# A change to a kernel

A Trainium2 kernel in Tile. Each change is traced through the code before it is run; then its result is given, and at the end why.

## The inputs

From the reference program:

~~~python
D_MODEL = 1024
BATCH = 1
SEQ = 512
DEPTH = 2
CHUNK = 64
HEAD_DIM = 64
ATT_HEADS = 6
ATT_WIDTH = ATT_HEADS * HEAD_DIM
ATT_LEFT_CHUNKS = 8
ATT_BAND = (ATT_LEFT_CHUNKS + 1) * CHUNK
REL_CLIP = 128
CONV_WIDTH = D_MODEL // 4
CONV_KERNEL = 31
RET_HEADS = 6
RET_WIDTH = RET_HEADS * HEAD_DIM
D_MIX = ATT_WIDTH + CONV_WIDTH + RET_WIDTH
D_IN = 3 * ATT_WIDTH + 2 * CONV_WIDTH + 4 * RET_WIDTH
SPLITS = (ATT_WIDTH, 2 * ATT_WIDTH, 3 * ATT_WIDTH,
          3 * ATT_WIDTH + 2 * CONV_WIDTH,
          3 * ATT_WIDTH + 2 * CONV_WIDTH + RET_WIDTH,
          3 * ATT_WIDTH + 2 * CONV_WIDTH + 2 * RET_WIDTH,
          3 * ATT_WIDTH + 2 * CONV_WIDTH + 3 * RET_WIDTH)
D_FF = 4 * D_MODEL
ROPE_BASE = 10000.0
EPS = 1e-6
NEG_INF = -1e30
MLA_HEADS = 6
MLA_NOPE = 64
MLA_ROPE = 32
MLA_V = 64
MLA_Q_LORA = 256
MLA_KV_LORA = 128
NSA_HEADS = 6
NSA_KV_HEADS = 2
NSA_GROUP = NSA_HEADS // NSA_KV_HEADS
NSA_BRANCHES = 3
CMP_LEN = 32
CMP_STRIDE = 16
CMP_HIDDEN = 128
def setup_inputs(seed=0):
    out = dict(first_inputs(seed))
    for name, value in second_inputs(seed + 1).items():
        if name != "x":
            out[name + "_2"] = value
    return out
def setup_inputs(seed=0):
    import zlib
    import numpy as np
    out = dict(_drawn_inputs(seed))
    spreads = {}
    factors = {'norm_mlp_pre': 2.995,
     'norm_mlp_post': 3.146,
     'conv_ln_g': 3.345,
     'conv_ln_b': 3.552,
     'ffn1_norm_2': 8.0,
     'mix_norm_2': 8.0,
     'mla_q_norm_2': 8.0,
     'mla_kv_norm_2': 8.0,
     'nsa_gate_bias_2': 8.0,
     'nsa_cmp_pos_k_2': 8.0,
     'nsa_cmp_w1_k_2': 3.269,
     'nsa_cmp_w2_k_2': 3.128,
     'nsa_cmp_pos_v_2': 14.96,
     'ffn2_norm_2': 8.0,
     'final_norm_2': 8.167}
    for name, (base, spread) in spreads.items():
        noise = np.random.default_rng([zlib.crc32(name.encode()), seed]).standard_normal(out[name].shape)
        drawn = base * np.exp(spread * noise) if base else spread * noise
        out[name] = __import__('jax').numpy.asarray(drawn.astype(out[name].dtype))
    for name, factor in factors.items():
        out[name] = (out[name] * factor).astype(out[name].dtype)
    return out
~~~

## The kernel

This version passes the check below. Parts that the changes do not touch are left out, as marked.

~~~python
from contextlib import ExitStack, contextmanager
import numpy as np
import concourse.bacc as bacc
import concourse.bass as bass
import concourse.tile as tile
from concourse import mybir
from concourse.bass_utils import run_bass_kernel_spmd
from concourse.masks import make_identity
F32 = mybir.dt.float32
F32R = mybir.dt.float32r
I32 = mybir.dt.int32
AF = mybir.ActivationFunctionType
ALU = mybir.AluOpType
AX = mybir.AxisListType
PSUM = bass.MemoryType.PSUM
T = 512
D = 1024
KD = D // 128
NEG = -1e30
EPS = 1e-6
HALVES = ((0, 256), (256, 512))
FULL = ((0, 512),)
# ... lines 23 to 30 left out
RAW_BUFS = 3
W_BUFS = 4
AHEAD = 2
WARM = 9
SLOTS = 50
MIX1 = dict(b=6, v=8, c=2)
MIX2 = dict(b=6, v=4, w=4, c=2, x=1)
FFN = dict(a=26)
BANKS = dict(d=3, s=2, t=2, o=1)
LAGS = dict(rq=(1, 0, 2, 3), rk=(2, 1, 3, 2), conv=(0, 1, 0, 1), rg=(1, 2, 2, 1), ca=(0, 2, 1, 1), cg=(0, 2, 0, 2),
# ... lines 41 to 49 left out
CONV_STEP = 2
HEAD1 = 4
HEAD2 = 2
HEAD_STEPS = 2
CHAIN = 2
FACTOR_LAG = 4
# ... lines 56 to 96 left out
    def __init__(self):
        self.chunks, self.pos, self.seq = [], {}, []
    def add(self, blocks):
        cur = None
        for key, width, src in blocks:
            if cur is None or cur[0] + width > 1024:
                cur = [0, []]
                self.chunks.append(cur)
            self.pos[key] = (len(self.chunks) - 1, cur[0], width)
            cur[1].append((cur[0], src))
            cur[0] += width
    def lin(self, name, l, kname, cols):
        self.add(((kname, l, k), len(cols), (name, l, np.arange(128 * k, 128 * k + 128), cols)) for k in range(KD))
class Blank:
    def __getattr__(self, name):
        return self
    def __call__(self, *args, **kwargs):
        return self
    __getitem__ = __enter__ = __call__
    def __exit__(self, *args):
        return False
PAIRS = [(p, h) for p in range(3) for h in range(2)]
JOBS = dict(
# ... lines 120 to 124 left out
def _order(kinds):
    todo = {k: iter(v) for k, v in JOBS.items()}
    return [(k,) + next(todo[k]) for k in kinds.split()]
# ... lines 128 to 139 left out
    def down(key, name, l, part):
        p.add((key + (l, f, o), 128, (name, l, rr(f), rr(o))) for o in range(8) for f in range(*part))
# ... lines 142 to 180 left out
def _pack_weights(chunks, inputs):
    w = np.zeros((len(chunks), 128, 1024), np.float32)
    for i, (n, parts) in enumerate(chunks):
        for off, (name, l, rows, cols) in parts:
            m = inputs[name][l]
            ok = cols >= 0
            if ok.all() and (np.diff(cols) == 1).all() and (np.diff(rows) == 1).all():
                b = m[rows[0]:rows[-1] + 1, cols[0]:cols[-1] + 1]
                w[i, :, off:off + len(cols)] = b
            else:
                for j, c in enumerate(cols):
                    if c >= 0:
                        w[i, :, off + j] = m[rows, c]
    return w
VEC = {}
def _vec_cols():
    n = 0
    def put(key, cols):
        nonlocal n
        VEC[key] = (n, cols)
        n += cols
    for l in range(2):
        for nm in ("norm_mix_pre", "norm_mix_post", "norm_mlp_pre", "norm_mlp_post"):
            put((nm, l), 8)
        put(("conv_w", l), 62)
        for nm in ("conv_b", "conv_ln_g", "conv_ln_b"):
            put((nm, l), 2)
        for nm in ("ffn1_norm_2", "mix_norm_2", "ffn2_norm_2"):
# ... lines 209 to 216 left out
NVEC = _vec_cols()
def _pack_vec(inp):
    v = np.zeros((128, NVEC), np.float32)
    def put(key, a):
        o, n = VEC[key]
        v[:, o:o + n] = a
    for l in range(2):
        for nm in ("norm_mix_pre", "norm_mix_post", "norm_mlp_pre", "norm_mlp_post",
                   "ffn1_norm_2", "mix_norm_2", "ffn2_norm_2"):
            put((nm, l), inp[nm][l].reshape(8, 128).T)
        put(("conv_w", l), inp["conv_w"][l].reshape(31, 2, 128).transpose(2, 1, 0).reshape(128, 62))
        for nm in ("conv_b", "conv_ln_g", "conv_ln_b"):
# ... lines 229 to 233 left out
        for nm in "kv":
            pe = inp[f"nsa_cmp_pos_{nm}_2"][l]
            put((f"pos_{nm}", l), np.concatenate([pe[0:16].T, pe[16:32].T], axis=0))
    o, n = VEC["final_norm_2", 0]
    v[:, o:o + n] = inp["final_norm_2"].reshape(8, 128).T
    return v
def _bias_master(rel_bias):
    p = np.arange(128)[:, None]
    c = np.arange(512)[None, :]
    idx = np.clip(p + 384 - c, -128, 128) + 128
    m = rel_bias[:, :, idx]
    m[:, :, np.broadcast_to((c >= 448) & (p < 64), idx.shape)] = NEG
    return np.ascontiguousarray(m.astype(np.float32, copy=False))
def _tables():
# ... lines 248 to 250 left out
    half = 32
# ... lines 252 to 267 left out
    def rope(rot):
        h = rot // 2
        fr = (f(500000.0) ** (-np.arange(h, dtype=f) / f(h))).astype(f)
        a = (pos[None, :] * fr[:, None]).astype(f).astype(np.float64)
        return np.concatenate([np.cos(a)] * 2, 0), np.concatenate([-np.sin(a), np.sin(a)], 0)
# ... lines 273 to 276 left out
        ns[64 * g:64 * g + 16] = s
    c, s = rope(32)
    tabs["rope"] = np.stack([nc_, ns, np.concatenate([c, s, c, s], 0)])
    q = np.arange(128)[:, None]
    k = np.arange(512)[None, :]
    tabs["causal"] = np.where(k - 384 > q, -NEG, 0.0)
    qq = np.arange(T).reshape(4, 128).T[:, :, None, None]
    b = np.arange(32)[None, None, None, :]
    ok = (16 * b + 31 <= qq) & (b < 31)
    tabs["cmpm"] = np.broadcast_to(np.where(ok, 0.0, -NEG), (128, 4, 6, 32)).reshape(128, 768)
    tabs["cmpv"] = (np.arange(T).reshape(4, 128).T >= 31).astype(f)
    return {k: np.ascontiguousarray(v, dtype=f) for k, v in tabs.items()}
CONSTS = ("ident", "one1", "m256", "m64", "tri", "neg1", "identr", "smask", "vec", "cmpv")
class Normed:
    def __init__(self, prog):
        self.hi, self.lo = ([prog.R(n) for _ in range(KD)] for n in ("hh", "hl"))
        self.rb, self.rt = prog.S(s="rb"), prog.SM("rt")
class Prog:
    def __init__(self, nc, tc, es, A, out, plan):
        self.nc, self.tc, self.A, self.out, self.plan = nc, tc, A, out, plan
        P = lambda n, b, **k: es.enter_context(tc.tile_pool(name=n, bufs=b, **k))
        self.cst = P("cst", 1)
        self.small = P("small", 24)
        self.rawp = P("raw", RAW_BUFS)
        self.wp = P("wts", W_BUFS)
        self.slots = P("s", SLOTS)
        self.dram = P("dram", 8, space=bass.MemoryType.DRAM)
        self.pools = {}
        self.ps = {t: P("ps_" + t, b, space=PSUM) for t, b in BANKS.items()}
        self.n = 0
        self.turn = 0
        self.pending, self.after = iter(()), iter(())
        self.eng = ENG0
        self.cur, self.loaded, self.live = -1, 0, {}
        self.asked, self.raws = 0, {}
        self.record = not plan.seq
        if not self.record:
            self.consts()
        else:
            self.__dict__.update(dict.fromkeys(CONSTS, nc))
            self.ones = dict.fromkeys((1024, 256, 128), nc)
    def phase(self, name, **bufs):
        es = ExitStack()
        self.pools = {t: es.enter_context(self.tc.tile_pool(name=self.nm(name + t), bufs=b)) for t, b in bufs.items()}
        return es
    def nm(self, s):
        self.n += 1
        return f"{s}_{self.n}"
    def S(self, dt=F32, s="t"):
        return self.slots.tile([128, 512], dt, tag="s", name=self.nm(s))
    def R(self, s="r"):
        return self.S(F32R, s)
    def AR(self, s="a"):
        return self.pools["a"].tile([128, 512], F32R, tag="a", name=self.nm(s))
    def big(self, dt=F32, s="big"):
        return self.pools["b"].tile([128, 1280], dt, tag="b", name=self.nm(s))
    def V(self, s="v"):
        return self.pools["v"].tile([128, 384], F32, tag="v", name=self.nm(s))
    def W(self, s="w"):
        return self.pools["w"].tile([128, 256], F32, tag="w", name=self.nm(s))
    def SM(self, s="sm"):
        return self.small.tile([128, 32], F32, tag="sm", name=self.nm(s))
    def bank(self, t, w):
        return self.ps[t].tile([128, w], F32, tag=t, name=self.nm("p" + t))
    def pd(self, w=512):
        return self.bank("d", w)
    def psc(self, w=512):
        return self.bank("s", w)
    def ptr(self, w=512):
        return self.bank("t", w)
    def po(self, w=512):
        return self.bank("o", w)
    def pf(self, w=512):
        turns = "".join(t * b for t, b in BANKS.items())
        self.turn = (self.turn + 1) % len(turns)
        return self.bank(turns[self.turn], w)
    @contextmanager
    def in_order(self, last, names):
# ... lines 355 to 360 left out
        for i in list(seen[n:]):
            if i.engine not in engines:
                continue
            if i.engine in last:
                self.tc.add_manual_dep(i, last[i.engine], mybir.DependencyInfo(
                    mybir.DependencyClass.NoSync, mybir.DependencyReason.DATA), reason="in_order")
            last[i.engine] = i.name
    def consts(self):
        nc, A = self.nc, self.A
        def c(nm, shape, dt=F32):
            return self.cst.tile(shape, dt, tag=nm, name=nm)
        self.ident = c("ident", [128, 128])
        make_identity(nc, self.ident)
        self.ones = {}
        for d in (1024, 256, 128):
            self.ones[d] = c(f"ones{d}", [128, 1])
            nc.vector.memset(self.ones[d], 1.0 / d)
        self.one1 = c("one1", [128, 1])
        nc.vector.memset(self.one1, 1.0)
        self.m256 = c("m256", [128, 128])
        nc.vector.memset(self.m256, 1.0 / 256)
        self.m64 = c("m64", [128, 128])
        nc.vector.memset(self.m64, 0.0)
        nc.vector.memset(self.m64[0:64, 0:64], 1.0 / 64)
        nc.vector.memset(self.m64[64:128, 64:128], 1.0 / 64)
        self.tri = c("tri", [128, 128], F32R)
        nc.gpsimd.memset(self.tri.bitcast(F32), -1.0)
        nc.gpsimd.affine_select(self.tri, self.tri, pattern=[[-1, 128]], compare_op=ALU.is_ge,
                                fill=0.0, base=0, channel_multiplier=1)
        self.neg1 = c("neg1", [128, 128], F32R)
        nc.gpsimd.memset(self.neg1.bitcast(F32), -1.0)
        self.identr = c("identr", [128, 128], F32R)
        nc.vector.tensor_copy(self.identr, self.ident)
        self.smask = c("smask", [128, 128], F32R)
        nc.gpsimd.memset(self.smask.bitcast(F32), NEG)
        nc.gpsimd.affine_select(self.smask, self.smask, pattern=[[-1, 128]], compare_op=ALU.is_ge,
                                fill=0.0, base=0, channel_multiplier=1)
        nc.scalar.activation(c("warm", [128, 1]), self.one1, AF.Copy)
        ps = self.po(128)
        for _ in range(WARM):
            nc.tensor.matmul(ps, self.m256, self.m256, start=True, stop=True)
        self.vec = c("vec", [128, NVEC])
        self.cmpv = c("cmpv", [128, 4])
    def late_consts(self):
        if not self.record:
            self.nc.sync.dma_start(self.cmpv, self.A["cmpv"])
    def v(self, key, l, j=0, n=1):
        o, _ = VEC[key, l]
        return self.vec[:, o + j:o + j + n]
    def chunk(self, c):
        nc, seq = self.nc, self.plan.seq
        recent = seq[max(0, self.cur + 1 - W_BUFS):self.cur + 1]
        if c not in recent:
            self.cur += 1
            if self.record:
                seq.append(c)
            assert seq[self.cur] == c
        self.fetch(self.cur + 1 + AHEAD)
        return self.live[c]
    def fetch_raw(self, end):
        seq = self.plan.seq
        while self.asked < min(end, len(seq)):
            i = seq[self.asked]
            self.asked += 1
            n = self.plan.chunks[i][0]
            raw = self.raws[i] = self.rawp.tile([128, 1024], F32, tag="raw", name=self.nm("raw"))
            self.nc.sync.dma_start(raw[:, :n], self.A["w"][i][:, :n])
    def fetch(self, end):
        nc, seq = self.nc, self.plan.seq
        while self.loaded < min(end, len(seq)):
# ... lines 431 to 435 left out
            h = self.wp.tile([128, 1024], F32R, tag="wh", name=self.nm("wh"))
            lo = self.wp.tile([128, 1024], F32R, tag="wl", name=self.nm("wl"))
            nc.scalar.activation(h[:, :n], raw[:, :n], AF.Copy)
            eng = nc.gpsimd if self.eng["wlo"] == "g" else nc.vector
            eng.tensor_tensor(lo[:, :n], raw[:, :n], h[:, :n].bitcast(F32), op=ALU.subtract)
            self.live[i] = (h, lo, raw)
    def blk(self, key):
        c, o, w = self.plan.pos[key]
        h, lo, _ = self.chunk(c)
        return h[:, o:o + w], lo[:, o:o + w]
    def blk_raw(self, key):
        c, o, w = self.plan.pos[key]
        return self.chunk(c)[2][:, o:o + w]
    def dense(self, ps, keys, rh, rl, t0=0, t1=512, first=True, last=True):
        mm, n = self.nc.tensor.matmul, len(keys)
        for j, key in enumerate(keys):
            h, lo = self.blk(key)
            mm(ps, h, rh[j][:, t0:t1], start=first and j == 0, stop=False)
            mm(ps, h, rl[j][:, t0:t1], start=False, stop=False)
            mm(ps, lo, rh[j][:, t0:t1], start=False, stop=last and j == n - 1)
    def lin(self, name, l, hd, bank=None):
        ps = (bank or self.pd)()
        self.dense(ps, [(name, l, k) for k in range(KD)], hd.hi, hd.lo)
        return ps
    def lin_tok(self, name, l, hd, width, tt, banks, sink):
        mm = self.nc.tensor.matmul
        ps = {t: b(width) for t, b in zip(tt, banks)}
# ... lines 463 to 470 left out
        def end():
            for t in tt:
                sink(t, ps[t], hd.rt[:, t:t + 1])
        return end
    def scaled(self, ps, hd, s="sc"):
        t = self.S(s=s)
        self.nc.vector.tensor_tensor(t, ps, hd.rb, op=ALU.mult)
        return t
    def open_mix(self, tok, names, l, hd, sink, halves):
        name, width = tok
        ps, ends = [self.pd() for _ in names], []
        for t0, t1 in HALVES if halves else FULL:
            ends.append(self.lin_tok(name, l, hd, width, range(t0 // 128, t1 // 128),
                                     (self.psc, self.pd) if halves and t0 == 0 else (self.psc, self.ptr) * 2, sink))
            for p, nm in zip(ps, names):
                self.dense(p[:, t0:t1], [(nm, l, k) for k in range(KD)], hd.hi, hd.lo, t0, t1)
                self.step()
            self.drain()
        for end in ends:
            end()
        return ps
    def copy(self, kind, dst, src, scale=None):
        nc, e = self.nc, self.eng[kind]
        if e == "a":
            nc.scalar.activation(dst, src, AF.Identity, scale=1.0 if scale is None else scale)
        elif scale is None:
            (nc.vector if e == "v" else nc.gpsimd).tensor_copy(dst, src)
        else:
            (nc.vector if e == "v" else nc.gpsimd).tensor_scalar(dst, src, scale, None, op0=ALU.mult)
    def hi(self, dst, src, scale=1.0):
        self.nc.scalar.activation(dst, src, AF.Copy, scale=scale)
    def lo(self, dst, src, hi, scale=None):
        if scale is None:
            self.nc.vector.tensor_tensor(dst, src, hi.bitcast(F32), op=ALU.subtract)
        else:
            self.nc.vector.scalar_tensor_tensor(dst, src, scale, hi.bitcast(F32), op0=ALU.mult, op1=ALU.subtract)
    def split(self, src, scale=None, s="sp"):
        h, l = self.R(s + "h"), self.R(s + "l")
        self.hi(h, src, 1.0 if scale is None else scale)
        self.lo(l, src, h, scale)
        return h, l
    def movings(self, src, scale=None):
        out = []
        for half in range(2):
            a, b = slice(64 * half, 64 * half + 64), slice(64 - 64 * half, 128 - 64 * half)
            m, lo = self.R("mh"), self.R("ml")
            self.nc.gpsimd.memset(lo[b].bitcast(F32), 0.0)
            self.hi(m[a], src[a], 1.0 if scale is None else scale)
            self.copy("mh", m[b], src[a], scale)
            self.lo(lo[a], src[a], m[a], scale)
            out.append((m, lo))
        return out
    def qk(self, ps, st, mv, c, stop=True):
        m, lo = mv
        self.nc.tensor.matmul(ps, st, m[:, c], start=True, stop=False)
        self.nc.tensor.matmul(ps, st, lo[:, c], start=False, stop=stop)
    def still(self, src, half, scale=None):
        a, b = slice(64 * half, 64 * half + 64), slice(64 - 64 * half, 128 - 64 * half)
        s = self.R("st")
        self.hi(s[a], src[a], 1.0 if scale is None else scale)
        self.lo(s[b], src[a], s[a], scale)
        return s
    def rstd(self, pc, n):
        nc = self.nc
        v, y, a = (self.SM(x)[:, :n] for x in "vya")
        yi = y.bitcast(I32)
        nc.vector.tensor_scalar(v, pc, EPS, None, op0=ALU.add)
        nc.vector.tensor_scalar(yi, v.bitcast(I32), 1, None, op0=ALU.logical_shift_right)
        nc.vector.tensor_scalar(yi, yi, -1, 0x5F3759DF, op0=ALU.mult, op1=ALU.add)
        for _ in range(3):
            nc.vector.tensor_tensor(a, y, y, op=ALU.mult)
            nc.vector.scalar_tensor_tensor(a, a, -0.5, v, op0=ALU.mult, op1=ALU.mult)
            nc.vector.scalar_tensor_tensor(y, a, 1.5, y, op0=ALU.add, op1=ALU.mult)
        return y
    def bcast_rows(self, y, nt, g, bank=None):
        nc = self.nc
        rb = (bank or self.ptr)(nt * 128)
        if g > 1:
            bt = self.S(s="bt")
            nc.vector.tensor_copy(
                bt[:, :nt * 128].rearrange("p (n r) -> p n r", n=nt * g),
                y.rearrange("p (n o) -> p n o", o=1).to_broadcast([128, nt * g, 128 // g]))
        for t in range(nt):
            s = slice(128 * t, 128 * t + 128)
            nc.tensor.transpose(rb[:, s], bt[:, s] if g > 1 else y[:, t:t + 1].to_broadcast([128, 128]), self.ident)
        return rb
    def mean_rstd(self, accs, d, t0=0, t1=512, bank=None):
        nc, nt = self.nc, (t1 - t0) // 128
        pc = (bank or self.ptr)(nt)
        for t in range(nt):
            for i, acc in enumerate(accs):
                nc.tensor.matmul(pc[:, t:t + 1], acc[:, t0 + 128 * t:t0 + 128 * t + 128], self.ones[d],
                                 start=i == 0, stop=i == len(accs) - 1)
        return self.rstd(pc, nt)
    def rms_bcast(self, accs, d, t0=0, t1=512, bank=None):
        return self.bcast_rows(self.mean_rstd(accs, d, t0, t1, bank), (t1 - t0) // 128, 1, bank)
    def add_sq(self, acc, x, first):
        nc = self.nc
        if first:
            nc.scalar.activation(acc, x, AF.Square)
            return
        t = self.S(s="sq")
        w = t[:, :acc.shape[-1]]
        nc.scalar.activation(w, x, AF.Square)
        nc.vector.tensor_tensor(acc, acc, w, op=ALU.add)
    def gained(self, x, g, hd, k, t0=0, t1=512):
        s, g = slice(t0, t1), g[:, k:k + 1]
        self.nc.scalar.activation(hd.hi[k][:, s], x[:, s], AF.Identity, scale=g)
        self.nc.vector.scalar_tensor_tensor(hd.lo[k][:, s], x[:, s], g, hd.hi[k][:, s].bitcast(F32),
                                            op0=ALU.mult, op1=ALU.subtract)
    def factor_parts(self, hd, accs, lag=0):
        for _ in range(lag):
            yield
        y = self.mean_rstd(accs, 1024, bank=self.po)
        self.nc.vector.tensor_copy(hd.rt[:, 0:4], y)
        yield
        yield
        self.nc.scalar.activation(hd.rb, self.bcast_rows(y, 4, 1, self.po), AF.Copy)
    def factor(self, hd, accs):
        for _ in self.factor_parts(hd, accs):
            pass
    def softmax(self, scores, master, gate=None, negated=True):
        nc = self.nc
        st = self.SM("st")
        P = self.big(s="P")
        P = [P[:, o:o + 128 * (qt + 1)] for qt, o in enumerate((0, 128, 384, 768))]
        for qt in range(4):
# ... lines 598 to 608 left out
            else:
                nc.vector.tensor_tensor_reduce(p, ps, master[:, 512 - n:512], 1.0, -3.0e38,
                                               op0=ALU.add, op1=ALU.max, accum_out=m)
                nc.vector.tensor_scalar(m, m, -1.0, None, op0=ALU.mult)
            nc.scalar.activation(p[:, :n], p[:, :n], AF.Exp, bias=m, scale=-1.0 if negated else 1.0,
                                 accum_out=st[:, 4 + qt:5 + qt])
        yield
# ... lines 616 to 622 left out
    KOFF = (0, 512, 896, 1152)
    def key_parts(self, t):
        return [t[:, o:o + 512 - 128 * kt] for kt, o in enumerate(self.KOFF)]
    def transpose_p(self, P):
        nc = self.nc
        out = self.big(s="pt")
        for kts in ((0,), (1,), (2, 3)):
            pt, o = self.ptr(), 0
            for kt in kts:
                for qt in range(kt, 4):
                    nc.tensor.transpose(pt[:, o:o + 128], P[qt][:, 128 * kt:128 * kt + 128], self.ident)
                    o += 128
            a = self.KOFF[kts[0]]
            self.copy(f"pt{kts[0]}", out[:, a:a + o], pt[:, :o])
        return self.key_parts(out)
    def pipeline(self, jobs):
        going = []
        def advance():
            for entry in list(going):
                kind, job, stage, wait = entry
                if wait:
                    entry[3] -= 1
                elif next(job, self) is self:
                    going.remove(entry)
                else:
                    entry[2:] = stage + 1, (LAGS.get(kind, ()) + (0,) * 32)[stage + 1]
        for kind, job in jobs:
            advance()
            next(job)
            going.append([kind, job, 0, (LAGS.get(kind, ()) + (0,))[0]])
        while going:
            advance()
    def pv(self, po, v, o, pts, start=True, stop=True):
        for kt in range(4):
            for i, pt in enumerate(pts):
                a = 64 * i
                self.nc.tensor.matmul(po[a:a + 64, 128 * kt:512], v[kt][:, o + a:o + a + 64], pt[kt],
                                      start=start and kt == 0, stop=stop and kt == 3, skip_group_check=True)
    def mix1(self, l, hd, halves):
        nc, A = self.nc, self.A
        mm = nc.tensor.matmul
        mix = {}
        rv, av = {}, {}
        def v_sink(dst):
            def sink(t, ps, r):
                dst[t] = self.V("v")
                self.copy("av", dst[t], ps, r)
            return sink
        def rotated(nm, p):
            ps = opened.pop(nm) if p == 0 else self.lin(("w_in", nm, p), l, hd)
            j = 2 * (nm == "rk")
            raw, sw, ct, sn = self.scaled(ps, hd), self.S(s="sw"), self.S(s="ct"), self.S(s="sn")
            for a, b in ((0, 32), (32, 0), (64, 96), (96, 64)):
                nc.sync.dma_start(sw[a:a + 32], raw[b:b + 32])
            nc.sync.dma_start(ct, A["ret"][p, j])
            nc.sync.dma_start(sn, A["ret"][p, j + 1])
            yield
            nc.vector.tensor_tensor(raw, raw, ct, op=ALU.mult)
            nc.vector.tensor_tensor(sw, sw, sn, op=ALU.mult)
            nc.vector.tensor_tensor(raw, raw, sw, op=ALU.add)
            if nm == "rq":
                rot["q", p] = self.movings(raw)
            else:
                rot["k", p] = [self.still(raw, i) for i in range(2)]
        rot, ys, pts = {}, {}, {}
        def retention(p, half):
# ... lines 689 to 699 left out
            for kt in range(4):
                nc.gpsimd.affine_select(pt[kt][:, 0:128], pt[kt][:, 0:128], pattern=[[1, 128]],
                                        compare_op=ALU.is_ge, fill=0.0, base=0, channel_multiplier=-1)
            pts[p, half] = pt
            yield
            if half == 0:
                return
            po = self.po()
            self.pv(po, rv, 128 * p, [pts.pop((p, i)) for i in range(2)])
            y = ys[p] = self.S(s="y")
            self.copy("y", y, po)
            yield
            mu = self.ptr()
            mm(mu, self.m64, y, start=True, stop=True)
            nc.vector.tensor_tensor(y, y, mu, op=ALU.subtract)
            sq = self.S(s="sq")
            nc.scalar.activation(sq, y, AF.Square)
            yield
            pc = self.ptr(8)
            for t in range(4):
                mm(pc[:, 2 * t:2 * t + 2], sq[:, 128 * t:128 * t + 128], self.m64[:, 0:128:64], start=True, stop=True)
            rb = self.bcast_rows(self.rstd(pc, 8), 4, 2)
            nc.vector.tensor_tensor(y, y, rb, op=ALU.mult)
        def gate_ret(p):
            ps = self.lin(("w_in", "rg", p), l, hd)
            g, th = self.scaled(ps, hd), self.S(s="th")
            nc.scalar.activation(th, g, AF.Tanh, scale=0.5)
            nc.vector.scalar_tensor_tensor(th, th, 1.0, g, op0=ALU.add, op1=ALU.mult)
            yield
            y = ys.pop(p)
            nc.vector.scalar_tensor_tensor(y, y, 0.5, th, op0=ALU.mult, op1=ALU.mult)
            mix[5 + p] = self.split(y, s="mr")
        th, cy = {}, {}
        def conv_gate(p):
            ps = self.lin(("w_in", "cg", p), l, hd)
            th[p] = self.scaled(ps, hd)
            nc.scalar.activation(th[p], th[p], AF.Tanh, scale=0.5)
            nc.vector.scalar_tensor_tensor(th[p], th[p], 1.0, hd.rb, op0=ALU.add, op1=ALU.mult)
            yield
        def conv_in(p):
            ps = self.lin(("w_in", "ca", p), l, hd)
            y = cy[p] = self.pools["c"].tile([128, 544], F32, tag="cy", name=self.nm("cy"))
            nc.gpsimd.memset(y[:, 0:30], 0.0)
            nc.vector.scalar_tensor_tensor(y[:, 30:542], ps, 0.5, th.pop(p), op0=ALU.mult, op1=ALU.mult)
            yield
        def conv():
# ... lines 746 to 757 left out
            yield
            mu = self.ptr()
            mm(mu, self.m256, s, start=True, stop=True)
            acc = self.S(s="acc")
            for p in range(2):
                nc.vector.tensor_tensor(cs[p], cs[p], mu, op=ALU.subtract)
                self.add_sq(acc, cs[p], p == 0)
            yield
# ... lines 766 to 780 left out
        def values():
            self.lin_tok(("w_in", "av"), l, hd, 384, range(4), (self.pd, self.pd, self.psc, self.ptr), v_sink(av))()
            yield
        aq, ak = {}, {}
        def att_q(p):
            ps = self.lin(("w_in", "aq", p), l, hd)
            ps = self.scaled(ps, hd)
            aq[p] = [self.still(ps, i, 0.125) for i in range(2)]
            yield
        def att_k(p):
            ps = self.lin(("w_in", "ak", p), l, hd)
            ak[p] = self.movings(self.scaled(ps, hd))
            yield
# ... lines 794 to 797 left out
            def scores(qt, ps):
                self.qk(ps, q[:, 128 * qt:128 * qt + 128], k, slice(0, 128 * (qt + 1)))
# ... lines 800 to 803 left out
            po = self.po()
            self.pv(po, av, 128 * p, [pts.pop((p, i)) for i in range(2)])
            mix[p] = self.split(po, s="ma")
        f = []
        def out(o):
            ps = self.pd()
            self.dense(ps, [("wo1", l, k, o) for k in WOUT1_A], [mix[k][0] for k in WOUT1_A],
                       [mix[k][1] for k in WOUT1_A])
            f.append(self.S(s="f"))
            nc.scalar.activation(f[o], ps, AF.Copy)
            yield
        opened = dict(zip(("rq", "rk"), self.open_mix((("w_in", "rv"), 384), [("w_in", "rq", 0), ("w_in", "rk", 0)],
                                                      l, hd, v_sink(rv), halves)))
        kinds = dict(rq=lambda p: rotated("rq", p), rk=lambda p: rotated("rk", p), cg=conv_gate, ca=conv_in,
                     ret=retention, conv=conv, rg=gate_ret, av=values, aq=att_q, ak=att_k, att=attention, wo=out)
        self.pipeline((job[0], kinds[job[0]](*job[1:])) for job in ORDER1)
        return mix, f
    def tail(self, keys_of, rh, rl, sink, done, halves):
        for t0, t1 in HALVES if halves else FULL:
            for i, o in enumerate(range(8) if t0 == 0 else reversed(range(8))):
                ps = self.pf(t1 - t0)
                self.dense(ps, keys_of(o), rh, rl, t0, t1)
                sink(i, o, ps, t0, t1)
                self.step()
            self.drain()
            self.pending = done(t0, t1)
        if not halves:
            self.drain()
    def step(self):
        next(self.pending, None)
    def drain(self):
        for _ in self.pending:
            pass
        self.pending, self.after = self.after, iter(())
    def post_norm1(self, xs, f, g_post, g_next, late):
        nc = self.nc
        acc, last, acc2, hd = self.S(s="acc"), self.S(s="last"), self.S(s="acc2"), Normed(self)
        def sink(i, o, ps, t0, t1):
            s = slice(t0, t1)
            nc.vector.tensor_tensor(f[o][:, s], ps, f[o][:, s], op=ALU.add)
            if i < 7:
                self.add_sq(acc[:, s], f[o][:, s], i == 0)
            else:
                nc.scalar.activation(last[:, s], f[o][:, s], AF.Square)
# ... lines 848 to 873 left out
        hd = None if final else Normed(self)
        def sink(i, o, ps, t0, t1):
            s = slice(t0, t1)
            nc.vector.scalar_tensor_tensor(xs[o][:, s], ps, scale, xs[o][:, s], op0=ALU.mult, op1=ALU.add)
            if not final:
                self.gained(xs[o], g_next, hd, o, t0, t1)
            self.add_sq(acc[:, s], xs[o][:, s], i == 0)
# ... lines 881 to 894 left out
    def ffn(self, parts, head, names, l, hd, evict, partial):
# ... lines 896 to 916 left out
        def down(i, last=False):
            fs = range(*parts[i])
            args = (lambda o: [(("d", names[0]), l, f, o) for f in fs]), [act[f][0] for f in fs], [act[f][1] for f in fs]
            if last:
                return args
            for o in range(8):
                ps = self.pf()
                self.dense(ps, args[0](o), *args[1:])
                partial(i, o, ps)
            for f in fs:
                del act[f]
        for i in range(n - 2):
            up(i), down(i)
        up(n - 2), up(n - 1), down(n - 2)
        return down(n - 1, True)
    def layer1(self, l, xs, hd, g_after, halves):
        nc = self.nc
        with self.phase("mixa", **MIX1):
            self.eng = ENG1
            mix, f = self.mix1(l, hd, halves)
            sink, done, hd = self.post_norm1(xs, f, self.v("norm_mix_post", l, 0, 8), self.v("norm_mlp_pre", l, 0, 8),
                                             True)
            self.tail(lambda o: [("wo1", l, k, o) for k in WOUT1_B], [mix[k][0] for k in WOUT1_B],
                      [mix[k][1] for k in WOUT1_B], sink, done, True)
        with self.phase("ffna", **FFN):
            self.eng = ENG0
            f = [None] * 8
            def evict(ps):
                r = self.S(s="relu")
                nc.vector.scalar_tensor_tensor(r, ps, 0.0, hd.rb, op0=ALU.max, op1=ALU.mult)
                nc.scalar.activation(r, r, AF.Square)
                h, lo = self.act("ah"), self.act("al")
                self.hi(h, r)
                self.lo(lo, r, h)
                return h, lo
            def partial(i, o, ps):
                if i == 0:
                    f[o] = self.S(s="f")
                    nc.scalar.activation(f[o], ps, AF.Copy)
                else:
                    nc.vector.tensor_tensor(f[o], ps, f[o], op=ALU.add)
            args = self.ffn(PARTS1, HEAD1, ["up"], l, hd, evict, partial)
            sink, done, after = self.post_norm1(xs, f, self.v("norm_mlp_post", l, 0, 8), g_after, False)
            self.tail(*args, sink, done, True)
        return after
    def ffn2(self, i, l, xs, hd, g_after, head, final=False):
        nc = self.nc
        def evict(pg, pu):
            g, u, th, h, lo = self.scaled(pg, hd), self.S(s="u"), self.S(s="th"), self.act("ah"), self.act("al")
            nc.vector.scalar_tensor_tensor(u, pu, 0.5, hd.rb, op0=ALU.mult, op1=ALU.mult)
            nc.scalar.activation(th, g, AF.Tanh, scale=0.5)
            nc.vector.scalar_tensor_tensor(g, th, 1.0, g, op0=ALU.add, op1=ALU.mult)
            nc.vector.tensor_tensor(g, g, u, op=ALU.mult)
            self.hi(h, g)
            self.lo(lo, g, h)
            return h, lo
        def partial(_, o, ps):
            nc.vector.scalar_tensor_tensor(xs[o], ps, 0.5, xs[o], op0=ALU.mult, op1=ALU.add)
        with self.phase("ffnb", **FFN):
            self.eng = ENG0
            args = self.ffn(PARTS2, head, [f"g{i}", f"u{i}"], l, hd, evict, partial)
            sink, done, after = self.residual2(xs, 0.5, g_after, final)
            self.tail(*args, sink, done, final)
        return after
    def mix2(self, l, hd, xs, kept):
        nc = self.nc
        mix, sv, nx, cx = {}, {}, {}, {}
        opened = {p: {} for p in range(2)}
        opened[0] = dict(zip("kq", self.open_mix((("w_in_2", "sv"), 256), [("w_in_2", "sbk", 0), ("w_in_2", "sbq", 0)],
                                                 l, hd, self.values_to(sv), False)))
        def stick_in(nm, p):
            opened[p][nm[2]] = self.lin(("w_in_2", nm, p), l, hd)
            self.stick_side(opened[p], nm[2], hd)
            yield
        def values():
            nx["v"] = {}
            self.lin_tok(("w_in_2", "nv"), l, hd, 256, range(4), (self.pd, self.pd, self.psc, self.ptr),
                         self.values_to(nx["v"]))()
            yield
        def out(o):
            if o == 0:
                for j in range(8):
                    xs[j] = self.S(s="x")
                    nc.sync.dma_start(xs[j], kept[j])
            ps = self.pd()
            self.dense(ps, [("wo2", l, k, o) for k in WOUT2_A], [mix[k][0] for k in WOUT2_A],
                       [mix[k][1] for k in WOUT2_A])
            nc.vector.tensor_tensor(xs[o], ps, xs[o], op=ALU.add)
            yield
        kinds = dict(
            st=lambda p: self.stick(hd, mix, sv, p, opened[p]), sbk=lambda p: stick_in("sbk", p),
            sbq=lambda p: stick_in("sbq", p), ckv=lambda: self.latent(l, hd, cx, "ckv"),
            cq=lambda i: self.latent(l, hd, cx, "cq", i), uv=lambda: self.mla_values(l, cx),
# ... lines 1010 to 1016 left out
        return mix
    def values_to(self, dst):
        def sink(t, ps, r):
            dst[t] = self.W("v")
            self.copy("sv", dst[t], ps, r)
        return sink
    def stick_side(self, opened, nm, hd):
        ps = self.scaled(opened[nm], hd)
        opened[nm] = [self.still(ps, half) for half in range(2)] if nm == "k" else self.movings(ps, 0.125)
    def stick(self, hd, mix, sv, p, opened):
        nc = self.nc
        mm = nc.tensor.matmul
        if p == 0:
            self.stick_side(opened, "k", hd)
            self.stick_side(opened, "q", hd)
        ks, qs = opened["k"], opened["q"]
        sp = [[self.key_parts(self.big(F32R, "sp")) for _ in "hl"] for _ in range(2)]
        def first(kt):
            n, zs = 512 - 128 * kt, []
            for half in range(2):
                ps = (self.psc, self.ptr)[half]()
                z = ps[:, :n]
                self.qk(z, ks[half][:, 128 * kt:128 * kt + 128], qs[half], slice(128 * kt, 512))
                e = self.S(s="e")[:, :n]
                i = nc.scalar.activation(e, z, AF.Abs)
                if p == 0 and kt == 3 and half == 0:
                    with self.tc.issue_after(i.ins):
                        i = nc.scalar.preload_act_table_set("natural_log_exp_and_others")
                    with self.tc.issue_after(i.ins):
                        nc.scalar.activation(e, e, AF.Exp, scale=-1.0)
                else:
                    nc.scalar.activation(e, e, AF.Exp, scale=-1.0)
                nc.scalar.activation(e, e, AF.Ln, bias=self.one1)
                nc.vector.scalar_tensor_tensor(e, z, 0.0, e, op0=ALU.max, op1=ALU.add)
                nc.gpsimd.affine_select(e[:, 0:128], e[:, 0:128], pattern=[[1, 128]], compare_op=ALU.is_gt,
                                        fill=0.0, base=0, channel_multiplier=-1)
                h, lo = sp[half][0][kt], sp[half][1][kt]
                self.copy("sph", h, e)
                self.lo(lo, e, h)
                zs.append(ps)
            return zs
        def second(kt, zs):
            n = 512 - 128 * kt
            for half, ps in enumerate(zs):
                for j in range(3, kt - 1, -1):
                    w = self.tri if j == kt else self.neg1
                    for t in sp[half]:
                        mm(ps[:, 128 * (j - kt):n], w, t[j], start=False, stop=False, skip_group_check=True)
                mm(ps[:, 0:128], self.identr, self.smask, start=False, stop=True, skip_group_check=True)
                a[kt, half] = self.S(s="a")[:, :n]
                self.last_exp = nc.scalar.activation(a[kt, half], ps[:, :n], AF.Exp)
        def third(kt):
            if kt == 3:
                a["po"] = self.po()
            po = a["po"]
            for half in range(2):
                r = slice(64 * half, 64 * half + 64)
                o = 128 * p + 64 * half
                mm(po[r, 128 * kt:512], sv[kt][:, o:o + 64], a.pop((kt, half)), start=kt == 3, stop=kt == 0,
                   skip_group_check=True)
        a, zs = {}, first(3)
        for kt in (2, 1, 0):
            yield
# ... lines 1080 to 1090 left out
    def latent(self, l, hd, cx, nm, i=None):
        nc = self.nc
        key = (nm,) if i is None else (nm, i)
        ps = self.lin(("w_in_2",) + key, l, hd)
# ... lines 1095 to 1105 left out
        out = cx[nm] = []
        for j, t in enumerate(raw):
            nc.vector.scalar_tensor_tensor(t, t, self.v(gain, l, j), rb, op0=ALU.mult, op1=ALU.mult)
            out.append(self.split(t, s="cn"))
    def misc(self, l, hd, cx):
# ... lines 1111 to 1115 left out
        ps = self.scaled(self.lin(("w_in_2", "misc"), l, hd), hd)
# ... lines 1117 to 1119 left out
        nc.vector.tensor_tensor(t2[64:96], ps[32:64], rope[32:64], op=ALU.mult)
        hb = self.SM("hb")
        nc.vector.tensor_scalar(hb[:, 0:1], self.v("nsa_gate_bias_2", l), 0.5, None, op0=ALU.mult)
        gt = self.S(s="gt")
        with self.tc.issue_after(self.last_exp.ins):
            nc.scalar.activation(gt, ps, AF.Tanh, bias=hb[:, 0:1], scale=0.5)
        nc.vector.tensor_tensor(t1[64:96], t1[64:96], t2[64:96], op=ALU.add)
        self.hi(kp[64:96], t1[64:96])
        self.lo(kpl[64:96], t1[64:96], kp[64:96])
        yield
        pgt = self.ptr()
        for t in range(4):
            s = slice(128 * t, 128 * t + 128)
            nc.tensor.transpose(pgt[:, s], gt[:, s], self.ident)
        cx["gates"] = self.pools["c"].tile([128, 4, 18], F32, tag="gates", name=self.nm("gates"))
        nc.vector.tensor_scalar(cx["gates"], pgt.rearrange("p (t c) -> p t c", t=4)[:, :, 96:114], 0.5, 0.5,
                                op0=ALU.mult, op1=ALU.add)
    def mla_values(self, l, cx):
        mm = self.nc.tensor.matmul
# ... lines 1139 to 1141 left out
        for t in range(4):
            ps = self.pd(384)
            s = slice(128 * t, 128 * t + 128)
            mm(ps, ckv[0][:, s], wh, start=True, stop=False)
            mm(ps, ckv[1][:, s], wh, start=False, stop=False)
            mm(ps, ckv[0][:, s], wl, start=False, stop=True)
            v.append(self.V("v"))
            self.copy("uv", v[t], ps)
        cx["k"] = {}
        yield
    def mla_head(self, l, cx, mix, hh):
        nc = self.nc
        mm = nc.tensor.matmul
        p, half = divmod(hh, 2)
# ... lines 1156 to 1180 left out
        def scores(qt, ps):
            n, s = 128 * (qt + 1), slice(128 * qt, 128 * qt + 128)
            mm(ps, qh[0:96, s], kh[0:96, :n], start=True, stop=False)
            mm(ps, qh[0:96, s], kl[0:96, :n], start=False, stop=False)
            mm(ps, ql[0:96, s], kh[0:96, :n], start=False, stop=True)
        cx["pt", half] = yield from self.softmax(scores, cx["master"])
        yield
# ... lines 1188 to 1192 left out
    def nsa_in(self, l, hd, nx, nm, p=None):
# ... lines 1194 to 1200 left out
        ps = self.lin(("w_in_2", nm) + (() if p is None else (p,)), l, hd)
# ... lines 1202 to 1218 left out
        elif nm in ("ks", "kw"):
            nx[nm == "kw"] = self.movings(raw)
        else:
# ... lines 1222 to 1224 left out
            x = nx["x"][nm[0]] = self.pools["x"].tile([128, 2, 2, 512], F32R, tag="x", name=self.nm("xs"))
# ... lines 1226 to 1236 left out
        mm = nc.tensor.matmul
# ... lines 1238 to 1259 left out
        mm = nc.tensor.matmul
# ... lines 1261 to 1290 left out
        mm = nc.tensor.matmul
# ... lines 1292 to 1340 left out
        mm = self.nc.tensor.matmul
        q, k, v = nx["q"][p, g], nx[br][g], nx["v"]
        def scores(qt, ps):
            self.qk(ps, q[:, 128 * qt:128 * qt + 128], k, slice(0, 128 * (qt + 1)))
# ... lines 1345 to 1355 left out
    def layer2(self, l, xs, hd, g_after, final):
        nc = self.nc
        hd = self.ffn2(1, l, xs, hd, self.v("mix_norm_2", l, 0, 8), 0 if l else HEAD2)
        with self.phase("mixb", **MIX2):
            self.eng = ENG2
            kept = []
            for t in xs:
                kept.append(self.dram.tile([128, 512], F32, tag="xd", name=self.nm("xd")))
# ... lines 1364 to 1371 left out
        xs, hd, acc = [self.S(s="x") for _ in range(KD)], Normed(self), self.S(s="acc")
        g = self.v("norm_mix_pre", 0, 0, 8)
        def load(k, t0, t1):
            nc.sync.dma_start(xs[k][:, t0:t1], self.A["x"][k][:, t0:t1])
        def use(k, t0, t1):
            self.gained(xs[k], g, hd, k, t0, t1)
            self.add_sq(acc[:, t0:t1], xs[k][:, t0:t1], k == 0)
# ... lines 1379 to 1400 left out
        hd = self.layer1(0, xs, hd, self.v("norm_mix_pre", 1, 0, 8), False)
        hd = self.layer1(1, xs, hd, self.v("ffn1_norm_2", 0, 0, 8), True)
        hd = self.layer2(0, xs, hd, self.v("ffn1_norm_2", 1, 0, 8), False)
        self.layer2(1, xs, hd, self.v("final_norm_2", 0, 0, 8), True)
        self.drain()
def _arrays(inputs, plan):
    t = _tables()
    return {
        "w": _pack_weights(plan.chunks, inputs),
        "vec": _pack_vec(inputs),
        "bias": _bias_master(inputs["attn_rel_bias"]),
        "x": np.ascontiguousarray(inputs["x"][0].T.reshape(KD, 128, T)),
        **t,
    }
def kernel(**inputs):
# ... lines 1416 to 1419 left out
    A = {k: nc.dram_tensor(f"in_{k}", v.shape, mybir.dt.from_np(v.dtype), kind="ExternalInput").ap()
         for k, v in arrays.items()}
    out = nc.dram_tensor("out", (KD, 128, T), F32, kind="ExternalOutput").ap()
# ... lines 1423 to 1428 left out
~~~

## The check

Each version is built for the chip and then run in the instruction-level simulator with its race detector on. The run must end, and the outputs must be finite and agree with the reference within bounds. A version can fail by a data race, a semaphore race, a deadlock, NaN or inf, wrong values, a read of memory that it has not written, or a refusal by the build. The simulator fills memory that was never written with NaN and refuses most reads of bytes that still belong to an earlier tile. Tile gives a tile its slot at its first write; tiles of one tag take their slots in the order in which the code first writes them, while other ready work may be reordered; a deadlock over slots is found when the kernel is built.

## Change 1, to the kernel above

~~~diff
--- before.py
+++ after.py
@@ -286,7 +286,7 @@
     tabs["cmpm"] = np.broadcast_to(np.where(ok, 0.0, -NEG), (128, 4, 6, 32)).reshape(128, 768)
     tabs["cmpv"] = (np.arange(T).reshape(4, 128).T >= 31).astype(f)
     return {k: np.ascontiguousarray(v, dtype=f) for k, v in tabs.items()}
-CONSTS = ("ident", "one1", "m256", "m64", "tri", "neg1", "identr", "smask", "vec", "cmpv")
+CONSTS = ("ident", "one1", "m256", "m64", "tri", "neg1", "vec", "cmpv")
 class Normed:
     def __init__(self, prog):
         self.hi, self.lo = ([prog.R(n) for _ in range(KD)] for n in ("hh", "hl"))
@@ -389,12 +389,6 @@
                                 fill=0.0, base=0, channel_multiplier=1)
         self.neg1 = c("neg1", [128, 128], F32R)
         nc.gpsimd.memset(self.neg1.bitcast(F32), -1.0)
-        self.identr = c("identr", [128, 128], F32R)
-        nc.vector.tensor_copy(self.identr, self.ident)
-        self.smask = c("smask", [128, 128], F32R)
-        nc.gpsimd.memset(self.smask.bitcast(F32), NEG)
-        nc.gpsimd.affine_select(self.smask, self.smask, pattern=[[-1, 128]], compare_op=ALU.is_ge,
-                                fill=0.0, base=0, channel_multiplier=1)
         nc.scalar.activation(c("warm", [128, 1]), self.one1, AF.Copy)
         ps = self.po(128)
         for _ in range(WARM):
@@ -668,6 +662,12 @@
                 dst[t] = self.V("v")
                 self.copy("av", dst[t], ps, r)
             return sink
+        def centred(t, ps, r):
+            v_sink(rv)(t, ps, r)
+            v, m = rv[t].rearrange("p (h d) -> p h d", d=64), self.SM("vm")[:, 0:6]
+            nc.vector.tensor_reduce(m, v, axis=AX.X, op=ALU.add)
+            nc.vector.scalar_tensor_tensor(v, m.rearrange("p (h o) -> p h o", o=1).to_broadcast([128, 6, 64]), -1.0 / 64,
+                                           v, op0=ALU.mult, op1=ALU.add)
         def rotated(nm, p):
             ps = opened.pop(nm) if p == 0 else self.lin(("w_in", nm, p), l, hd)
             j = 2 * (nm == "rk")
@@ -709,9 +709,6 @@
             y = ys[p] = self.S(s="y")
             self.copy("y", y, po)
             yield
-            mu = self.ptr()
-            mm(mu, self.m64, y, start=True, stop=True)
-            nc.vector.tensor_tensor(y, y, mu, op=ALU.subtract)
             sq = self.S(s="sq")
             nc.scalar.activation(sq, y, AF.Square)
             yield
@@ -813,7 +810,7 @@
             nc.scalar.activation(f[o], ps, AF.Copy)
             yield
         opened = dict(zip(("rq", "rk"), self.open_mix((("w_in", "rv"), 384), [("w_in", "rq", 0), ("w_in", "rk", 0)],
-                                                      l, hd, v_sink(rv), halves)))
+                                                      l, hd, centred, halves)))
         kinds = dict(rq=lambda p: rotated("rq", p), rk=lambda p: rotated("rk", p), cg=conv_gate, ca=conv_in,
                      ret=retention, conv=conv, rg=gate_ret, av=values, aq=att_q, ak=att_k, att=attention, wo=out)
         self.pipeline((job[0], kinds[job[0]](*job[1:])) for job in ORDER1)
@@ -984,6 +981,8 @@
         opened = {p: {} for p in range(2)}
         opened[0] = dict(zip("kq", self.open_mix((("w_in_2", "sv"), 256), [("w_in_2", "sbk", 0), ("w_in_2", "sbq", 0)],
                                                  l, hd, self.values_to(sv), False)))
+        for nm in "kq":
+            self.stick_side(opened[0], nm, hd)
         def stick_in(nm, p):
             opened[p][nm[2]] = self.lin(("w_in_2", nm, p), l, hd)
             self.stick_side(opened[p], nm[2], hd)
@@ -1026,9 +1025,6 @@
     def stick(self, hd, mix, sv, p, opened):
         nc = self.nc
         mm = nc.tensor.matmul
-        if p == 0:
-            self.stick_side(opened, "k", hd)
-            self.stick_side(opened, "q", hd)
         ks, qs = opened["k"], opened["q"]
         sp = [[self.key_parts(self.big(F32R, "sp")) for _ in "hl"] for _ in range(2)]
         def first(kt):
@@ -1060,11 +1056,12 @@
             for half, ps in enumerate(zs):
                 for j in range(3, kt - 1, -1):
                     w = self.tri if j == kt else self.neg1
-                    for t in sp[half]:
-                        mm(ps[:, 128 * (j - kt):n], w, t[j], start=False, stop=False, skip_group_check=True)
-                mm(ps[:, 0:128], self.identr, self.smask, start=False, stop=True, skip_group_check=True)
-                a[kt, half] = self.S(s="a")[:, :n]
-                self.last_exp = nc.scalar.activation(a[kt, half], ps[:, :n], AF.Exp)
+                    for i, t in enumerate(sp[half]):
+                        mm(ps[:, 128 * (j - kt):n], w, t[j], start=False, stop=j == kt and i == 1, skip_group_check=True)
+                e = a[kt, half] = self.S(s="a")[:, :n]
+                self.last_exp = nc.scalar.activation(e, ps[:, :n], AF.Exp)
+                nc.gpsimd.affine_select(e[:, 0:128], e[:, 0:128], pattern=[[1, 128]], compare_op=ALU.is_gt,
+                                        fill=0.0, base=0, channel_multiplier=-1)
         def third(kt):
             if kt == 3:
                 a["po"] = self.po()
~~~

### Trace

1. The hunks in order.
- H1: `CONSTS` loses "identr" and "smask".
- H2: `consts` drops tiles `identr` and `smask` (pool cst), with one VectorE copy, one GpSimd memset and one `affine_select`.
- H3: new sink `centred`: a `V` tile [128,384], an `SM` slice [128,6] (tag "sm", 24 bufs), a `tensor_reduce` and a `scalar_tensor_tensor`.
- H4: `retention` drops `mu` (PSUM tag "t"), its matmul and the subtraction.
- H5: `open_mix` for "rv" receives `centred`.
- H6, H7: the two `stick_side` calls for p=0 move from `stick` into `mix2`, directly after `open_mix`.
- H8: `second` drops the `identr`/`smask` matmul and moves `stop`. A GpSimd `affine_select` on `e[:, 0:128]` now follows the Exp.

2. H1, H2. The printed uses of `identr` and `smask` are the copy, the fill and the matmul in `second`, all removed. Several functions (attention, softmax, compressed, stick and others) are partly left out, so other uses cannot be seen. The GpSimd order becomes memset `tri`, select `tri`, memset `neg1`, with no new dependency between them.

3. H3–H5, the arithmetic. `pv` writes `po[64i+d, q] = sum_k v[k, o+64i+d] * pt[k, q]`. The old `mm(mu, self.m64, y)` averaged over the 64 partitions of each head: mu[q] = sum_k pt[k,q] · mean_d v[k,d]. Subtracting mean_d from v before the product gives the same result by linearity. Is the grouping the same? `rv[t]` is 384 = 6×64 wide. `pv` is called with o = 128p and a = 64i, so head h = 2p+i covers columns 64h..64h+63. `"p (h d) -> p h d", d=64` uses those same columns. `tensor_reduce` over X of [128,6,64] gives [128,6]. The update computes m·(−1/64) + v. The variance step then squares an already centred `y`, as before.

4. H3, operands and order. `v_sink` writes all 384 columns through `self.copy("av", dst[t], ps, r)`, and the reduce reads them afterwards. The reduce writes `m`, which the next VectorE instruction reads. The Trainium skill (VectorE: DVE Perf Modes) warns that a same-engine read-after-write needs a semaphore. Both accesses are on pool tiles, for which Tile emits the waits. Both SBUF inputs start at partition 0, so the quadrant hang condition is not met. A broadcast input through `to_broadcast` with step 0 reads only the six written columns. The "sm" tile is released after the update: four short-lived tiles per layer, among 24 slots. Removing `mu` removes one use of tag "t" and its waits on PE and VectorE. The Square on ScalarE still depends on `self.copy("y", y, po)` through `y`.

5. H6, H7. `open_mix` returns two `pd` banks. `stick_side` reads each through `scaled` (which needs `hd.rb`) and builds 2 `still` tiles plus 4 `movings` tiles in pool "s". Is `hd.rb` traced as written by then? `open_mix` ends with `self.drain()` and `end()`, which reads `hd.rt`. `factor_parts` writes `rt` and then `rb` in one generator, and `drain` runs a pending generator to its end. Which generator is pending is set in left-out lines (`done`, `residual2`). In `mix1`, `rotated` reads `hd.rb` right after `open_mix`, and the job order in `mix2` is left out. The "d" banks are released earlier, which eases pressure. The six slots become live earlier, out of 50. That total cannot be formed from the printed lines.

6. H8, PSUM flags. `qk` closes with `stop=True`, and the later matmuls use `start=False`. For kt=3: n=128, j=3 only, two matmuls, stop on i=1. For kt=2: n=256, j=3 writes columns 128:256 and j=2 writes 0:256. For kt=0: j=3..0, and the last covers 0:512. All columns had their bits set by `qk` (`start=True` over `:n`), so every later matmul accumulates. The Trainium skill (PSUM — Partial Sum Buffer) states that the last-matmul flag has no observable effect. The moved `stop` therefore changes no data.

7. H8, which entries the mask covers. Old `smask`: with pattern −1 and multiplier +1, NEG was kept where p − c ≥ 0, meaning key ≥ query. Identity × `smask` added −1e30 there, and Exp gave 0. New select: with pattern +1 and multiplier −1, `is_gt` keeps c − p > 0 and fills 0 where c ≤ p. The set is identical. The select runs on an SBUF tile, which is legal for GpSimd, and it runs in place after the Exp. `third` reads `a[kt, half]` after it through the tile dependency. If the Exp result is finite, the masked values match.

8. H8, what the Exp now sees at masked entries. In the diagonal block, ps[k,q] = z[k,q] − sum over keys p ≥ k of sp[p,q], because `tri` is −1 for p ≥ column. In `first`, sp is softplus(z), zeroed by `affine_select(... is_gt, fill=0.0 ...)` wherever p ≥ q. For an unmasked k < q, the term p = k is included, so ps ≤ z − softplus(z) ≤ 0 and Exp ≤ 1. For a masked k ≥ q, every p ≥ k is also ≥ q, so all terms are zero. The later tiles j > kt add only to columns from 128(j−kt) onwards, never to 0:128. Hence ps = z, the raw score, and the Exp now computes exp(z) with nothing subtracted. fp32 overflows above z ≈ 88.7.

9. Size of z. `mix_norm_2` is scaled by 8.0, and it is the gain passed to `ffn2` for the input of `mix2`. `hd.rb` gives unit RMS before the gain. The base gain and the scale of `w_in_2` come from functions not printed. Take a base gain near 1 and a fan-in-scaled weight as an assumption. Then q and k have standard deviation about 8. With `movings(ps, 0.125)`, z has standard deviation 0.125 · 8 · 8 · √64 = 64. The threshold 88.7 is 1.4σ, about 8% of entries. The masked entries number 8256 per diagonal block, times 4 blocks and 2 halves per p, which is 66,048 per call. Even at σ = 22 (threshold at 4σ, p ≈ 3e-5), a few overflow per call. Only with σ below about 18 would none be likely.

10. Fate of the inf. The Exp writes +inf into `e[:, 0:128]` at those positions. The select then replaces them with 0.0, since it chooses between input and fill rather than multiplying. No matmul reads `e` before the select, so the final outputs stay finite and correct. The inf exists on the way: it is an activation result in SBUF, and it is the input of a GpSimd instruction. The old code never produced one, because z − 1e30 drove the Exp to 0. Whether the simulator stops at a non-finite intermediate is something the Trainium skill does not say. The failure list does name inf "on the way".

11. Weighing. Steps 2–7 close, leaving only the slot count and the `hd.rb` order resting on left-out lines. Step 8 shows that the removed mask was the only bound on the Exp argument for key ≥ query. Step 9 makes overflow near certain under the 8× gain, on every schedule. If intermediates are not checked, step 10 gives a pass, with the select as the line that closes it. The forecast is inf from the Exp in `second`, in the first `stick` of layer2.

Verdict before the run: it produces NaN or inf (chance of passing: 33 in 100).

### Result

The version produced NaN or inf.

~~~text
NonfiniteError: dt.float32@ps_2334_13544_set:[[512, 128], [1, 128]]_acted has 714 nonfinite elements, 4.35791015625%
~~~

## Trying a fix

Steps 8, 9 and 11 found this fault. `ps_2334` is a bank of tag "s", so half 0; 128 columns make it `kt == 3`. The 714 infinities are 4.36% of 16384 entries, or 8.6% of the 8256 masked. The argument needs a bound before `AF.Exp`.

~~~diff
--- before.py
+++ after.py
@@ -1060,5 +1060,6 @@
                         mm(ps[:, 128 * (j - kt):n], w, t[j], start=False, stop=j == kt and i == 1, skip_group_check=True)
                 e = a[kt, half] = self.S(s="a")[:, :n]
-                self.last_exp = nc.scalar.activation(e, ps[:, :n], AF.Exp)
+                nc.vector.tensor_scalar(e, ps[:, :n], 0.0, None, op0=ALU.min)
+                self.last_exp = nc.scalar.activation(e, e, AF.Exp)
                 nc.gpsimd.affine_select(e[:, 0:128], e[:, 0:128], pattern=[[1, 128]], compare_op=ALU.is_gt,
                                         fill=0.0, base=0, channel_multiplier=-1)
~~~

After the minimum with 0.0 every Exp result is at most 1. Kept entries are at most 0 up to rounding, so they hold their value, and the select still zeroes the masked ones. No tile or slot is added; VectorE now makes the first write of `e`. The remaining risks are the slot lifetimes lengthened by the earlier `stick_side` calls and a value error in the centring, the second of which the first failure could have hidden. It does not look likely. Chance of passing: 86 in 100.

The patched version passed the check.

The run confirms that bounding the Exp argument cures the overflow; the patched version was not run on a chip. It keeps every hunk of change 1, though no run tested one alone. It gives up a direct Exp from PSUM: VectorE now takes a pass over all `n` columns, although masked entries lie only in `e[:, 0:128]`. The slot lifetimes and the centring, doubted in the forecast, also passed together.

## Why change 1 failed

The deciding rule comes from the message: the simulator stops at a non-finite activation result, before a later select can overwrite it. Before the change, `mm(ps[:, 0:128], self.identr, self.smask, ...)` added NEG ahead of the Exp and protected it. By the code, the failing version's select would replace those entries with 0.0 before `third` reads them, so its outputs would likely stay finite (not run).

The trace in hindsight. Step 8 decided it, and it holds. One sentence of step 10 is false: it quotes the failure list as naming inf "on the way", but the check says only "NaN or inf" and asks for finite outputs, so it left open whether an intermediate counts. That doubt is settled, since the simulator does stop at one.

Step 9 rested on an assumed base gain and weight scale, yet its estimate of about 8% fits the message if all the non-finite elements are masked ones. Steps 2 and 5 rested on left-out lines. Step 11 is false where it says that only the slot count and the `hd.rb` order do so, since step 2 also leaves open whether unprinted lines use `identr` or `smask`. The patched version keeps the removal of `identr` and `smask`, `centred`, the removal of `mu`, the moved `stick_side` calls and the moved `stop`, and it passed the check with them together.

To carry over. When a mask moves from before an Exp (an added −1e30) to after it (a select to zero), work out the Exp's argument at the masked positions and compare it with about 88.7 under the input scales, because the check stops at an inf even if it is overwritten next.
